# A change to a kernel

A Trainium2 kernel in raw Bass. Each change is traced through the code before it is run; then its result is given, and at the end why.

## The inputs

From the reference program:

~~~python
D_MODEL = 1024
BATCH = 1
SEQ = 256
DEPTH = 1
HEAD_DIM = 64
A_GROUPS = 4
A_WIDTH = A_GROUPS * HEAD_DIM
CHUNK = 128
B_HEADS = 6
B_WIDTH = B_HEADS * HEAD_DIM
DIL_PAIRS = ((128, 1), (512, 4), (2048, 16))
C_HEADS_PER_GROUP = 2
C_GROUPS = len(DIL_PAIRS)
C_HEADS = C_GROUPS * C_HEADS_PER_GROUP
C_WIDTH = C_HEADS * HEAD_DIM
C_DILATIONS = tuple(d for (w, d) in DIL_PAIRS for _ in range(C_HEADS_PER_GROUP))
N_OFFSETS = DIL_PAIRS[0][0] // DIL_PAIRS[0][1] + 1
MIX_WIDTH = A_WIDTH + B_WIDTH + C_WIDTH
IN_WIDTH = 2 * A_WIDTH + 3 * B_WIDTH + 3 * C_WIDTH
Q_BLOCK = 128
D_FF = 2816
CONV_WIDTH = 3
ROPE_THETA = 10000.0
EPS = 1e-6
N_MOD = 6
DEPTH_2 = 2
GRID_W = 64
N_HEADS = 16
N_KV_HEADS = 4
HEAD_DIM_2 = D_MODEL // N_HEADS
GROUP = N_HEADS // N_KV_HEADS
ATTN_QKV = N_HEADS * HEAD_DIM_2 + 2 * N_KV_HEADS * HEAD_DIM_2
GLA_HEADS = 4
GLA_DK = D_MODEL // 2 // GLA_HEADS
GLA_DV = D_MODEL // GLA_HEADS
GLA_QK = GLA_HEADS * GLA_DK
GLA_V = GLA_HEADS * GLA_DV
def setup_inputs(seed=0):
    out = dict(first_inputs(seed))
    for name, value in second_inputs(seed + 1).items():
        if name != "x":
            out[name + "_2"] = value
    return out
def setup_inputs(seed=0):
    import zlib
    import numpy as np
    out = dict(_drawn_inputs(seed))
    spreads = {}
    factors = {'g_sgu': 3.627,
     'conv_b': 2.971,
     'attn_q_norm_2': 8.0,
     'attn_k_norm_2': 6.744,
     'gla_b_gate_2': 3.091,
     'gla_out_norm_2': 3.114}
    for name, (base, spread) in spreads.items():
        noise = np.random.default_rng([zlib.crc32(name.encode()), seed]).standard_normal(out[name].shape)
        drawn = base * np.exp(spread * noise) if base else spread * noise
        out[name] = __import__('jax').numpy.asarray(drawn.astype(out[name].dtype))
    for name, factor in factors.items():
        out[name] = (out[name] * factor).astype(out[name].dtype)
    return out
~~~

## The kernel

This version passes the check below. Parts that the changes do not touch are left out, as marked.

~~~python
from contextlib import ExitStack
import numpy as np
import concourse.bass as bass
from concourse import mybir
ALU = mybir.AluOpType
ACT = mybir.ActivationFunctionType
AX = mybir.AxisListType
F32 = mybir.dt.float32
F32R = mybir.dt.float32r
P = 128
D = 1024
S = 256
KT = D // P
TT = S // P
# ... lines 15 to 20 left out
CHUNK = KT * S
RAW_SLOTS = 4
SPLIT_SLOTS = 3
# ... lines 24 to 33 left out
FIRST_CHUNKS = 4
# ... lines 35 to 50 left out
ROWS = [
# ... lines 52 to 87 left out
    out["after"], out["twice"] = np.tile(k > q, (1, TT)), np.tile(1.0 + (k == q), (1, TT))
# ... lines 89 to 95 left out
def weight_stream():
    ada = [("ada", p, q) for p in range(2, 6) for q in range(4)]
# ... lines 98 to 117 left out
    return s
STREAM = weight_stream()
LOAD_OF = {key: n for n, key in enumerate(STREAM)}
SPLITS = [key for key in STREAM if key[0] != "ada"]
# ... lines 122 to 136 stand in the diff
             7: [("win_a", 4), ("win_a", 5), ("v_norm",), ("stick_b", 0), ("stick_b", 1), ("high_in", 9)],
             8: [("gate_mix",), ("mod", 2), ("low_in", 9), ("stick_a", 2), ("stick_a", 3), ("high_in", 10)],
             9: [("stick_a", 4), ("stick_b", 2), ("win_b",), ("stick_b", 3), ("stick_a", 5)],
             10: [("stick_b", 4), ("stick_b", 5), ("win_c", 0), ("win_c", 1), ("split", 1, 0), ("split", 1, 1),
                  ("stick_c", 0), ("win_c", 2), ("win_c", 3), ("win_d", 0), ("stick_c", 1), ("split", 1, 2),
                  ("win_c", 4), ("win_c", 5), ("win_d", 1), ("split", 1, 3), ("stick_c", 2), ("mod", 3),
                  ("win_d", 2), ("split", 1, 4), ("split", 1, 5), ("split", 1, 6), ("split", 1, 7)]}
    for n in range(FIRST_CHUNKS, 11):
# ... lines 145 to 216 left out
def build(nc, a, out, known):
    marks, banks, counts, sems = {}, {}, {}, {}
    ctx = ExitStack()
    with ctx:
# ... lines 221 to 226 left out
        def mark(name, *event, by=1):
            counts[name] = counts.get(name, 0) + by
            assert (name, *event) not in marks, (name, event)
            marks[(name, *event)] = (name, counts[name])
            return sem(name), by
        def same(event, as_event):
            assert event not in marks, event
            marks[event] = marks[as_event]
        def at(*event):
            name, value = (event[0], 1) if known is None else known[0][event]
            return sem(name), value
        raw = sb("raw", [P, RAW_SLOTS, CHUNK])
        w_hi = sb("w_hi", [P, SPLIT_SLOTS, CHUNK], F32R)
        w_lo = sb("w_lo", [P, SPLIT_SLOTS, CHUNK], F32R)
        const = sb("const", [P, CONST_COLS])
        rows = sb("rows", [P, len(ROWS), P])
        cols = sb("cols", [P, N_COLS])
        mod = sb("mod", [P, 48])
        gain = sb("gain", [P, 4, KT])
        c_rep = sb("c_rep", [P, KT, 32])
        ada = sb("ada", [P, 2, D])
        x_t = sb("x_t", [P, KT, S])
        h_hi = sb("h_hi", [P, KT, S], F32R)
        h_lo = sb("h_lo", [P, KT, S], F32R)
        y_t = sb("y_t", [P, KT, S])
        rstd = sb("rstd", [P, S])
# ... lines 253 to 256 left out
        rstd_x = sb("rstd_x", [P, S])
# ... lines 258 to 262 left out
        small = sb("small", [P, P])
# ... lines 264 to 267 left out
        def cst(name):
            o, w = CONST_AT[name]
            return const[:, o:o + w]
        def col(name, i=0, n=1):
            return cols[:, COL_AT[name] + i:COL_AT[name] + i + n]
# ... lines 273 to 280 left out
        def take(pe, *job):
            if job[0] == "in":
                b = IN_BANKS[ring["chunks"] % len(IN_BANKS)]
                ring["chunks"] += 1
            else:
                b = ring["set"][ring["n"] % len(ring["set"])]
                ring["n"] += 1
            if b in ring["last"]:
                pe.wait_ge(*evacuated(*ring["last"][b]))
            ring["last"][b] = job
            banks[job] = b
            return psum[b]
        def first_sum(n, m):
            return psum[n][:, m * S:(m + 1) * S]
        def bank(*job):
            return psum[0 if known is None else known[1][job]]
# ... lines 297 to 325 left out
        pair = area(0, 4).rearrange("p (b t) s -> p b t s", b=2)
        gla_sq, mid = work[:, 4:8, :], small[:, 0:4].rearrange("p (n t) -> p n t", n=2)
        g_last = ada[:, 1, :]
        w_gate = ada[:, 0, :].rearrange("p (n e) -> p n e", n=2)
# ... lines 330 to 335 stand in the diff
            o = 16 * (t % 2) + 4 * first
            return small[:, o:o + 4]
        def wview(buf, slot, kt):
            return buf[:, slot, :].rearrange("p (k c) -> p k c", k=kt)
# ... lines 340 to 353 left out
            o = j * 3 * S + n * S + m * P if n < 3 else QK + j * S + m * P
            return buf[:, slot, o:o + P]
        def early_home(p, q):
            o = 8 * (2 * (q - 2) + 1 - p) * S
            return arena[:, o:o + CHUNK].rearrange("p (k c) -> p k c", k=KT)
        def landed(n):
            return at(f"raw_landed{n % RAW_SLOTS}", n)
        block = ctx.enter_context(nc.Block())
        @block.sync
        def _(sp):
            def column_chunk(w, c0, n=S):
                return w[:, c0:c0 + n].rearrange("(k p) c -> p k c", p=P)
            def row_chunk(w, r0):
                return w[r0:r0 + S, :].rearrange("(k p) c -> p k c", p=P)
            def sources(key):
                kind, n = key[0], key[-1]
                if kind == "ada" and key[1] < 2:
                    return [(0, column_chunk(a["w_ada"][0], key[1] * D + n * S))], KT
                if kind == "ada":
# ... lines 373 to 399 left out
            def load_rows(j):
                at_row = 0
                for name, n in ROWS[j].items():
                    if name in ("q_norm", "k_norm"):
                        g = a[f"attn_{name}_2"]
                        for e in range(2):
                            sp.dma_start(rows[at_row:at_row + 1, j, e * HD:(e + 1) * HD], g)\
                                .then_inc(*mark(f"rows{j}_landed", name, e, by=16))
                    else:
                        if name == "b_gate":
                            v = a["gla_b_gate_2"][0]
                        elif name.startswith("conv_w"):
                            v = a["conv_w"][0, int(name[-1]):int(name[-1]) + 1]
                        else:
                            v = a[{"norm_mix": "norm_mix_2", "norm_mlp": "norm_mlp_2",
                                   "out_norm": "gla_out_norm_2"}.get(name, name)]
                        v = v.rearrange("(n p) -> n p", p=P) if len(v.shape) == 1 else \
                            v.rearrange("o (n p) -> (o n) p", p=P)
                        sp.dma_start(rows[at_row:at_row + n, j, :], v)\
                            .then_inc(*mark(f"rows{j}_landed", name, by=16))
                    at_row += n
            def load_const(part):
                o, n = CONST_PARTS[part]
                sp.dma_start(const[:, o:o + n], a["const"][:, o:o + n]).then_inc(*mark(f"{part}_landed", 0, by=16))
            def load_positions():
                sp.dma_start(pos_i[:, :], a["positions"].broadcast_to([P, S])).then_inc(*mark("pos_landed", 0, by=16))
            def load_mixers():
                load_const("more_const")
                sp.wait_ge(*at("ada_added", 1, 2))
                sp.dma_start(w_sp_r, a["w_sp"][0].rearrange("g t s -> t g s")).then_inc(*mark("w_sp_landed", 0, by=16))
            def load_b_sp():
                for g in range(4):
                    sp.dma_start(b_sp_b[64 * (g % 2):64 * (g % 2) + 64, g // 2, :],
                                 a["b_sp"][0, g:g + 1, :].broadcast_to([64, P])).then_inc(*mark("b_sp_landed", g, by=16))
            def load_early(q):
                for p in (1, 0):
# ... lines 436 to 442 stand in the diff
                       LOAD_OF[("gate", 4)]: lambda: load_const("late_const")}
            load_rows(0)
            load_const("const")
            for n, key in enumerate(STREAM):
                if n in between:
                    between[n]()
                if n >= RAW_SLOTS:
                    old = STREAM[n - RAW_SLOTS]
                    if old[0] == "ada":
                        sp.wait_ge(*at("ada_added", *old[1:]))
                    else:
                        sp.wait_ge(*at("w_lo", SPLIT_OF[old]))
                slot = n % RAW_SLOTS
# ... lines 456 to 464 stand in the diff
                    w = a["attn_w_o_2"][0][:, c0:c0 + 512].rearrange("(t e j p) c -> t e p j c", t=2, e=2, j=4)
                    for e in range(2):
                        event = (n,) if e else (n, "part", e)
                        sp.dma_start(wview(raw, slot, 4)[HD * e:HD * e + HD, :, :], w[t, e])\
                            .then_inc(*mark(f"raw_landed{slot}", *event, by=16))
                    continue
                parts, kt = sources(key)
                for j, (c0, src) in enumerate(parts):
                    dst = wview(raw, slot, kt)[:, :, c0:c0 + src.shape[2]]
                    event = (n,) if j == len(parts) - 1 else (n, "part", j)
                    sp.dma_start(dst, src).then_inc(*mark(f"raw_landed{slot}", *event, by=16))
            for t in range(TT):
                sp.wait_ge(*at("y_right", t))
                sp.dma_start(out[0, t * P:(t + 1) * P, 512:D], y_rows[:, t, 512:D])\
                    .then_inc(*mark("out_landed", t, by=16))
# ... lines 480 to 482 left out
        def _(act):
            done = {"hi": 0}
            def weights_upto(n):
# ... lines 486 to 497 stand in the diff
                        act.activation(chunk(w_hi, m % SPLIT_SLOTS, SPLITS[m]), chunk_raw(r % RAW_SLOTS, SPLITS[m]),
                                       ACT.Copy).then_inc(*mark("w_hi", m))
                    done["hi"] += 1
            def ahead(key):
                weights_upto(SPLIT_OF[key] + SPLIT_SLOTS - 1)
            def high(idx, k, src, func=ACT.Copy, **kw):
# ... lines 504 to 507 left out
                elif idx == 7 or idx == 8:
                    if k == 4 and idx == 7:
                        act.wait_ge(*at("chunk_used", SPLIT_OF[LAST_USE[6]]))
                    if k in (4, 6) and idx == 8:
                        act.wait_ge(*at("chunk_used", SPLIT_OF[("gla_out", k // 2)]))
                elif k == 0 and idx > 0:
                    act.wait_ge(*at("chunk_used", SPLIT_OF[LAST_USE[idx - 1]]))
# ... lines 515 to 518 left out
            def unscaled(i):
                for k in range(KT):
                    act.wait_ge(*at("x_new", X_OF_NORM[i], k))
                    high(SET_OF_NORM[i], k, x_t[:, k, :], ACT.Identity, scale=norm_gain(i)[:, k:k + 1])
            def squares(i, n):
                for k in (2 * n, 2 * n + 1):
                    act.wait_ge(*at("x_new", X_OF_NORM.get(i, i), k))
                    act.activation(work[:, k, :], x_t[:, k, :], ACT.Square).then_inc(*mark("square", i, k))
            def quarters(i):
                act.wait_ge(*at("job", "quarter", i))
                n = 2 if i == 2 else 1
                act.activation(work[:, 0:n, :].rearrange("p n s -> p (n s)"), bank("quarter", i)[:, 0:n * S], ACT.Copy)\
                    .then_inc(*mark("act_read", "quarter", i))
            def sums():
                act.wait_ge(*at("job", "sum", 2))
# ... lines 534 to 536 left out
                act.activation(spare[:, 0, :], rstd[:, :], ACT.Exp, scale=-1.0).then_inc(*mark("first_squared", 0))
                act.wait_ge(*at("dve_read", "sum", 2))
# ... lines 539 to 541 left out
                act.activation(rstd_x[:, :], spare[:, 1, :], ACT.Exp, scale=-0.5).then_inc(*mark("rstd_both", 3))
                act.activation(rstd[:, :], rstd[:, :], ACT.Exp, scale=-0.5).then_inc(*mark("first_rstd", 0))
            def total(i):
                act.wait_ge(*at("job", "sum", i))
                act.activation(rstd[:, :], bank("sum", i)[:, 0:S], ACT.Ln, scale=1.0 / (32 * D), bias=cst("eps"))\
                    .then_inc(*mark("act_read", "sum", i))
                act.wait_ge(*at("act_read", "sum", i))
                act.activation(rstd[:, :], rstd[:, :], ACT.Exp, scale=-0.5).then_inc(*mark("rstd", i))
            def copy(job, dst, func=ACT.Copy, **kw):
                act.wait_ge(*at("job", *job))
# ... lines 552 to 561 stand in the diff
                    if p > 1:
                        act.wait_ge(*(at("job", "mod", p - 2, 3) if p < 4 else at("job", "mod", p - 2)))
                    act.activation(ada[:, p % 2, 0:512], bank("ada", p)[:, :], ACT.Copy).then_inc(*mark("act_read", "ada", p))
            def part(p, q):
# ... lines 566 to 585 stand in the diff
            def round_first(n):
                weights_upto(n)
            def first(q):
                act.wait_ge(*at("dve_read", "mod", 0, q))
                for k in (2 * q, 2 * q + 1):
                    act.wait_ge(*at("normed", 0, k))
                    high(0, k, y_t[:, k, :], ACT.Identity, bias=mod[:, k:k + 1])
            def scaled(i):
                for k in range(KT):
                    act.wait_ge(*at("normed", i, k))
                    high(SET_OF_NORM[i], k, y_t[:, k, :], ACT.Identity, bias=mod[:, 24 * i + k:24 * i + k + 1])
            def evict(n):
                act.wait_ge(*at("job", "in", n, 1))
                for m in range(2):
                    t = 2 * n + m
                    dst, scale = (cqk[:, t, :], 0.125 if t < 3 else 1.0) if n < 3 else (bq_t[:, t - 6, :], 0.125)
                    act.activation(dst, first_sum(n, m), ACT.Copy, scale=scale).then_inc(*mark("act_read", "in", n, m))
            def take_in(n):
                for m in range(2):
                    job = ("in", n, m)
                    t = 2 * n + m
                    if n == IN_U:
                        act.wait_ge(*at("job", "w_sp", 0))
# ... lines 609 to 625 left out
            def v_norm():
# ... lines 627 to 630 left out
                act.activation(small[:, 8:16], small[:, 8:16], ACT.Exp, scale=-0.5).then_inc(*mark("v_rstd", 0))
# ... lines 632 to 641 left out
            def win_a(h):
# ... lines 643 to 645 left out
                for q in range(TT):
                    pr = win_p(h)[:, 0:P] if q == 0 else win_p(h)[:, P:SP3]
                    act.activation(pr, pr, ACT.Exp, bias=small[:, 32 + 2 * h + q:33 + 2 * h + q],
                                   accum_out=small[:, 48 + 2 * h + q:49 + 2 * h + q]).then_inc(*mark("win_exp", h, q))
# ... lines 650 to 657 left out
            def ff_up(i):
# ... lines 659 to 664 left out
                for f in range(2):
# ... lines 666 to 668 left out
                    act.activation(ff_g[:, f, :], bank("gate", i, f)[:, 0:S], ACT.Identity,
                                   scale=col("conv_w2", 2 * i + f), bias=col("conv_b", 2 * i + f))\
                        .then_inc(*mark("ff_newest", "gate", i, f))
                ahead(("val", i))
                for f in range(2):
# ... lines 674 to 676 left out
                    act.activation(ff_v[:, f, :], bank("val", i, f)[:, 0:S], ACT.Identity,
                                   scale=col("conv_w2", 22 + 2 * i + f), bias=col("conv_b", 22 + 2 * i + f))\
# ... lines 679 to 726 left out
            def att_exps(t):
# ... lines 728 to 730 left out
                for n in range(2):
                    for q in range(TT):
                        j = TT * n + q
                        act.activation(att_p[:, 2 * (t % 2) + n, q, :], bank("att", t, n)[:, q * S:(q + 1) * S], ACT.Exp,
                                       scale=q_mean[:, q, 2 * t + n:2 * t + n + 1], bias=pair_small(t, 1)[:, j:j + 1],
                                       accum_out=pair_small(t, 2)[:, j:j + 1])\
# ... lines 737 to 782 left out
            def gate(h):
# ... lines 784 to 786 left out
                for n in range(2):
                    act.activation(work[:, n, :], bank("logit", h)[:, n * S:(n + 1) * S], ACT.Abs,
                                   bias=col("b_gate", 4 * n + h)).then_inc(*mark("gate_abs", h, n))
# ... lines 790 to 797 left out
                act.activation(qe[:, h, :, :], work[:, 6:8, :], ACT.Exp, scale=1.0 / 16).then_inc(*mark("decay", h, 0))
                act.activation(ke[:, h, :, :], work[:, 6:8, :], ACT.Exp, scale=-1.0 / 16).then_inc(*mark("decay", h, 1))
            def mix(h):
# ... lines 801 to 803 left out
                act.activation(pair[:, h % 2, :, :], bank("pair_fwd", h)[:, :].rearrange("p (t s) -> p t s", t=TT),
                               ACT.Copy).then_inc(*mark("act_read", "pair_fwd", h))
# ... lines 806 to 812 left out
            def head_root(h):
# ... lines 814 to 816 left out
                act.activation(work[:, h, :], bank("gla_sum", h)[:, 0:S], ACT.Ln, scale=1.0 / S, bias=cst("eps"))\
                    .then_inc(*mark("act_read", "gla_sum", h))
                act.wait_ge(*at("act_read", "gla_sum", h))
                act.activation(work[:, h, :], work[:, h, :], ACT.Exp, scale=-0.5).then_inc(*mark("gla_rstd", h))
            def down_rows(i):
                ahead(("mlp_out", 1, i))
            def finish():
                act.wait_ge(*at("w_lo", len(SPLITS) - 1))
                for t in range(TT):
                    for half in range(2):
                        act.wait_ge(*at("summed", "mlp_out", 1, t, half))
                        act.activation(y_t[:, 2 * half:2 * half + 2, :].rearrange("p n s -> p (n s)"),
                                       sum_rows(t, half)[:, :], ACT.Square,
                                       accum_out=small[:, 64 + 2 * half + t:65 + 2 * half + t])\
# ... lines 831 to 833 left out
                    act.activation(small[:, 70 + t:71 + t], small[:, 66 + t:67 + t], ACT.Ln, scale=1.0 / D,
                                   bias=small[:, 68 + t:69 + t]).then_inc(*mark("last_log", t))
                    act.wait_ge(*at("last_log", t))
                    act.activation(small[:, 72 + t:73 + t], small[:, 70 + t:71 + t], ACT.Exp, scale=-0.5)\
                        .then_inc(*mark("last_rstd", t))
                    act.wait_ge(*at("last_rstd", t))
                    act.wait_ge(*at("weighted", t, 0))
                    act.activation(y_rows[:, t, 0:512], weighted[:, t, 0:512], ACT.Identity, scale=small[:, 72 + t:73 + t])\
                        .then_inc(*mark("y_left", t))
# ... lines 843 to 849 stand in the diff
                     "project": project, "high_of": high_of, "ff_up": ff_up, "down": down, "qkv": qkv, "q_a": q_a,
                     "sums": sums, "k_a": k_a, "k_b": k_b, "values": values, "q_scale": q_scale, "att_exps": att_exps, "att_turned": att_turned,
                     "high_y": high_y, "mlp_up": mlp_up, "mlp_act": mlp_act, "gla": gla, "gla_in": gla_in, "gate": gate, "mix": mix,
                     "mixed": mixed, "down_rows": down_rows, "head_root": head_root, "finish": finish}
            for step in schedule():
                if step[0] in steps:
                    steps[step[0]](*step[1:])
        @block.vector
        def _(dve):
            done = {"lo": 0}
            def weights_lo_upto(n):
                while done["lo"] <= min(n, len(SPLITS) - 1):
# ... lines 862 to 864 left out
                    dve.wait_ge(*landed(r))
                    dve.wait_ge(*at("w_hi", m))
                    if key[0] == "rows_in":
# ... lines 868 to 871 left out
                        dve.tensor_tensor(w_lo[:, m % SPLIT_SLOTS, QK:CHUNK], raw[:, r % RAW_SLOTS, QK:CHUNK],
                                          w_hi[:, m % SPLIT_SLOTS, QK:CHUNK].bitcast(F32), ALU.subtract).then_inc(*mark("w_lo", m))
# ... lines 874 to 914 left out
            def sums():
                dve.wait_ge(*at("first_squared", 0))
                dve.tensor_tensor(spare[:, 1, :], bank("sum", 2)[:, S:2 * S], spare[:, 0, :], ALU.mult)\
                    .then_inc(*mark("dve_read", "sum", 2))
                dve.wait_ge(*at("log_second", 0))
                dve.tensor_tensor(spare[:, 1, :], spare[:, 0, :], rstd[:, :], ALU.add).then_inc(*mark("log_both", 0))
            def rescale(n):
                dve.wait_ge(*at("first_rstd", 0))
                for k in (2 * n, 2 * n + 1):
                    dve.scalar_tensor_tensor(out=x_t[:, k, :], in0=x_t[:, k, :], scalar=col("g_final", k),
                                             in1=rstd[:, :], op0=ALU.mult, op1=ALU.mult).then_inc(*mark("x_new", 3, k))
            def r_cols(i):
                dve.wait_ge(*at("job", "r_cols", i))
                dve.tensor_copy(r_col[:, :], bank("r_cols", i)[:, 0:TT]).then_inc(*mark("dve_read", "r_cols", i))
                if i == 3:
# ... lines 930 to 933 left out
                    dve.reciprocal(r_eps[:, TT:2 * TT], r_eps[:, 0:TT]).then_inc(*mark("r_eps", 1))
            def columns(j):
                dve.wait_ge(*at("job", "rows", j))
                o = COL_AT[next(iter(ROWS[j]))]
                n = sum(ROWS[j].values())
                dve.tensor_copy(cols[:, o:o + n], bank("rows", j)[:, 0:n]).then_inc(*mark("dve_read", "rows", j))
# ... lines 940 to 947 stand in the diff
                    for k in (2 * j, 2 * j + 1):
                        same(("x_new", 0, k), ("dve_read", "x", j))
            def angles():
# ... lines 951 to 954 left out
                dve.tensor_scalar(angle[:, 4, :], angle[:, 0, :], cst("inv_freq"), None, ALU.mult)\
# ... lines 956 to 960 left out
                dve.tensor_scalar(angle[:, 5, :], angle[:, 5, :], -MAGIC, None, ALU.add).then_inc(*mark("reduce", 3))
# ... lines 962 to 974 left out
            def mask_w_sp():
                dve.wait_ge(*at("more_const_landed", 0))
                for g in range(4):
                    dve.wait_ge(*at("job", "w_sp", 0))
                    dve.tensor_tensor(w_sp_t[:, g, :], bank("w_sp", 0)[:, g * P:(g + 1) * P], cst("upto"), ALU.mult)\
                        .then_inc(*(mark("dve_read", "w_sp", 0) if g == 3 else mark("w_sp_masked", g)))
            def modulation(p, q=None):
                if q is not None:
                    dve.wait_ge(*at("job", "mod", p, q))
                    o = KT * p + 2 * q
                    groups = bank("mod", p, q)[:, 0:S:32].rearrange("p (b g) -> p b g", g=4)
                    dve.tensor_reduce(mod[:, o:o + 2], groups, AX.X, ALU.add).then_inc(*mark("mod_summed", p, q))
                    dve.wait_ge(*at("mod_summed", p, q))
                    dve.wait_ge(*at("cols", 1))
                    dve.tensor_tensor(mod[:, o:o + 2], mod[:, o:o + 2], col("b_ada", o, 2), ALU.add)\
                        .then_inc(*mark("dve_read", "mod", p, q))
                    return
                dve.wait_ge(*at("job", "mod", p))
                sums = mod[:, KT * p:KT * p + KT].rearrange("p (h b) -> p b h", h=2)
                bias = col("b_ada", KT * p, KT).rearrange("p (h b) -> p b h", h=2)
                groups = bank("mod", p)[:, 0:512:32].rearrange("p (b k h) -> p b h k", k=2, h=2)
                dve.tensor_reduce(sums, groups, AX.X, ALU.add).then_inc(*mark("mod_summed", p))
                dve.wait_ge(*at("mod_summed", p))
                dve.tensor_tensor(sums, sums, bias, ALU.add).then_inc(*mark("dve_read", "mod", p))
            def gains(n, q=0):
                if n == 0:
                    dve.wait_ge(*at("dve_read", "mod", 1, q))
                    k = slice(2 * q, 2 * q + 2)
                    dve.scalar_tensor_tensor(out=gain[:, 0, k], in0=mod[:, KT + 2 * q:KT + 2 * q + 2], scalar=1.0,
                                             in1=col("g_mix", 2 * q, 2), op0=ALU.add, op1=ALU.mult)\
                        .then_inc(*mark("gains", 0, q))
                elif n == 1:
                    dve.wait_ge(*at("dve_read", "mod", 2))
                    dve.tensor_scalar(gain[:, 2, :], mod[:, 16:24], 1.0, None, ALU.add).then_inc(*mark("gains", 1))
                elif n == 2:
                    dve.wait_ge(*at("dve_read", "mod", 4))
                    dve.scalar_tensor_tensor(out=gain[:, 1, :], in0=mod[:, 32:40], scalar=1.0,
                                             in1=col("g_ffn", 0, KT), op0=ALU.add, op1=ALU.mult)\
                        .then_inc(*mark("gains", 2))
                else:
                    dve.wait_ge(*at("dve_read", "mod", 5))
                    dve.tensor_scalar(gain[:, 3, :], mod[:, 40:48], 1.0, None, ALU.add).then_inc(*mark("gains", 3))
                    dve.wait_ge(*at("gains", 3))
            def normed(i, k):
                dve.scalar_tensor_tensor(out=y_t[:, k, :], in0=x_t[:, k, :], scalar=gain[:, i, k:k + 1],
                                         in1=rstd[:, :], op0=ALU.mult, op1=ALU.mult).then_inc(*mark("normed", i, k))
            def quarter_normed(i, q):
                dve.wait_ge(*at("rstd", i))
                dve.wait_ge(*at("gains", i, q))
                for k in (2 * q, 2 * q + 1):
# ... lines 1025 to 1031 stand in the diff
                    .then_inc(*mark("w_hi_half", m))
            def round_low(n):
                if n < FIRST_CHUNKS:
                    dve.wait_ge(*at("w_hi_half", n))
                weights_lo_upto(n)
            def low_of_scaled(i, k):
                dve.wait_ge(*at("high", SET_OF_NORM[i], k))
                dve.scalar_tensor_tensor(out=h_lo[:, k, :], in0=y_t[:, k, :], scalar=mod[:, 24 * i + k:24 * i + k + 1],
                                         in1=h_hi[:, k, :].bitcast(F32), op0=ALU.add, op1=ALU.subtract)\
                    .then_inc(*mark("low", SET_OF_NORM[i], k))
            def first(q):
                for k in (2 * q, 2 * q + 1):
                    low_of_scaled(0, k)
            def scaled(i):
                dve.wait_ge(*at("rstd", i))
                dve.wait_ge(*at("gains", 2 * i))
                for k in range(KT + 1):
                    if k < KT:
                        normed(i, k)
                    if k > 0:
                        low_of_scaled(i, k - 1)
            def rope(n):
                angle_of = lambda j: angle[:, j:j + 1, :].broadcast_to([P, 2, S])
                both = cqk[:, 2 * n:2 * n + 2, :]
# ... lines 1056 to 1063 stand in the diff
                dve.tensor_tensor(work[:, 0:2, :], both, angle_of(1), ALU.mult).then_inc(*mark("rope_cos", n))
                dve.wait_ge(*at("rope_swapped", n))
                dve.tensor_tensor(work[:, 2:4, :], work[:, 2:4, :], angle_of(0), ALU.mult).then_inc(*mark("rope_sin", n))
                dve.wait_ge(*at("rope_sin", n))
                for m in range(2):
                    t = 2 * n + m
                    dst = cq_t[:, t, :] if t < 3 else ck_t[:, t - 3, :]
                    dve.tensor_tensor(dst, work[:, m, :], work[:, 2 + m, :], ALU.add).then_inc(*mark("roped", n, m))
            def v_norm():
                dve.wait_ge(*at("act_read", "in", IN_V, 1))
# ... lines 1074 to 1083 left out
            def gate_mix():
                dve.wait_ge(*at("b_sp_landed", 3))
                for m in range(2):
                    dve.wait_ge(*at("job", "gated", m))
                    if m == 0:
                        dve.wait_ge(*at("low", 0, KT - 1))
                        dve.wait_ge(*at("act_read", "in", IN_U, 1))
                    dve.scalar_tensor_tensor(out=blocks3(work[:, 4 + m, :]), in0=blocks3(bank("gated", m)[:, 0:S]),
                                             scalar=col("g_sgu", m),
                                             in1=b_sp_b[:, m:m + 1, :].broadcast_to([P, TT, P]),
                                             op0=ALU.mult, op1=ALU.add).then_inc(*mark("dve_read", "gated", m))
# ... lines 1095 to 1101 left out
            def stick_a(h):
                dve.wait_ge(*at("stick_act", h, 2))
                dve.scalar_tensor_tensor(out=stick(h), in0=bank("stick", h)[:, 0:SP3], scalar=0.0, in1=stick(h),
                                         op0=ALU.max, op1=ALU.add).then_inc(*mark("stick_soft", h))
# ... lines 1106 to 1128 left out
            def win_b():
# ... lines 1130 to 1133 left out
                spread = lambda ap: ap.rearrange("p (o x) -> p o x", o=1).broadcast_to([P, 3, 4])
# ... lines 1135 to 1399 left out
            def head_gate(j):
                dve.wait_ge(*at("gla_gate", j))
                dve.wait_ge(*at("head_normed", j))
                dve.tensor_tensor(y_t[:, j, :], y_t[:, j, :], gr[:, j, :], ALU.mult).then_inc(*mark("full", 7, j))
# ... lines 1404 to 1418 left out
            steps = {"setup": setup, "rows": columns, "angles": angles, "w_sp": mask_w_sp, "in": take_in, "down": down, "qkv": qkv,
# ... lines 1420 to 1427 left out
            for step in schedule():
                if step[0] in steps:
                    steps[step[0]](*step[1:])
        @block.tensor
        def _(pe):
            seen = set()
            def operand(idx, k):
                if (idx, k) not in seen:
                    seen.add((idx, k))
# ... lines 1437 to 1445 stand in the diff
            def used(key, event):
                same(("chunk_used", SPLIT_OF[key]), event)
            def high_by_both(dst, high, both, start):
                pe.matmul(dst, high, both[0], start=start, stop=False, skip_group_check=True)
                return pe.matmul(dst, high, both[1], start=False, stop=False, skip_group_check=True)
            def both_by_high(dst, both, high, start):
                pe.matmul(dst, both[0], high, start=start, stop=False, skip_group_check=True)
                return pe.matmul(dst, both[1], high, start=False, stop=False, skip_group_check=True)
# ... lines 1454 to 1496 left out
            def turn_rows(j):
                n = sum(ROWS[j].values())
                last = list(ROWS[j])[-1]
                pe.wait_ge(*(at(f"rows{j}_landed", last, 1) if last == "k_norm" else at(f"rows{j}_landed", last)))
                pe.transpose(take(pe, "rows", j)[:, 0:n], rows[0:n, j, :], cst("ident")[0:n, 0:n])\
                    .then_inc(*mark("job", "rows", j))
            def setup():
                pe.wait_ge(*at("const_landed", 0))
                turn_rows(0)
            def turn_x():
                pe.wait_ge(*at("x_landed", 0))
                for j in range(4):
                    dst = take(pe, "x", j)
                    for kk in range(2):
                        for t in range(TT):
                            k = 2 * j + kk
# ... lines 1513 to 1518 stand in the diff
                for g in range(4):
                    ins = pe.transpose(dst[:, g * P:(g + 1) * P], w_sp_r[:, g, :], cst("ident"))
                ins.then_inc(*mark("job", "w_sp", 0))
            def ada_step(p, q):
                r = LOAD_OF[("ada", p, q)]
# ... lines 1524 to 1529 left out
                pe.wait_ge(*landed(r))
# ... lines 1531 to 1537 left out
            def part(p, q):
# ... lines 1539 to 1542 left out
                else:
                    pe.wait_ge(*at("c_act", 0))
                ring["last"][ADA_BANK] = ("ada", p, q)
                banks[("ada", p, q)] = ADA_BANK
                pe.wait_ge(*(at(f"early{p}{q}_landed", 0) if q >= 2 else landed(r)))
# ... lines 1548 to 1553 left out
            def modulation(p, q=None):
                job = ("mod", p) if q is None else ("mod", p, q)
                pe.wait_ge(*at("act_read", "ada", *job[1:]))
                dst = take(pe, *job)
                first, n = (0, 4) if q is None else (q * S, 2)
                for b in range(n):
                    ins = pe.transpose(dst[:, b * P:(b + 1) * P], ada[:, p % 2, first + b * P:first + (b + 1) * P], cst("ident"))
                ins.then_inc(*mark("job", *job))
            def rows_high(q, j, half=None):
                slot, k = weights(("rows_in", q)), 2 * q + j
                if k == 0:
# ... lines 1565 to 1570 stand in the diff
                        ring["last"][n] = ("in", n, 1)
                    for m in range(2):
                        high_by_both(first_sum(n, m), row_tile(w_hi, slot, j, n, m), (h_hi[:, k, :], h_lo[:, k, :]),
                                     k == 0 and m == 0)
            def rows_low(q, half):
                key = ("rows_in", q)
# ... lines 1577 to 1593 left out
            def gate_mix():
                pe.wait_ge(*at("v_normed", 0))
                pe.wait_ge(*at("dve_read", "w_sp", 0))
# ... lines 1597 to 1604 left out
            def stick_a(h):
                if h % 2:
                    return
                pe.wait_ge(*at("act_read", "in", 5, 1))
# ... lines 1609 to 1788 left out
            def heads_out(q, half):
# ... lines 1790 to 1793 left out
                def high_part(o):
                    b = 4 + o // 2
                    first = q < 2 and half == 0 and o % 2 == 0
# ... lines 1797 to 1840 left out
            def quarters(i):
# ... lines 1842 to 1853 left out
            def sums():
                pe.wait_ge(*at("act_read", "quarter", 2))
                dst = take(pe, "sum", 2)
                for n in range(2):
                    ins = pe.matmul(dst[:, n * S:(n + 1) * S], cst("ones"), work[:, n, :], start=True, stop=True,
                                    skip_group_check=True)
                ins.then_inc(*mark("job", "sum", 2))
            def total(i):
# ... lines 1862 to 1907 left out
            def att_o(t):
# ... lines 1909 to 1911 left out
                for n in range(2):
                    g = 2 * (t // 4) + n
                    for k in range(TT):
                        ins = pe.matmul(dst[HD * n:HD * n + HD, 0:S], v2[:, k, g * HD:g * HD + HD],
                                        att_pt[:, 2 * (t % 2) + n, k, :], start=(k == 0), stop=(k == TT - 1),
                                        skip_group_check=True)
# ... lines 1918 to 1952 left out
            def mixed(h):
                pe.wait_ge(*at("paired", h))
                pe.wait_ge(*at("act_read", "gla", 8, 1))
                for m in range(2):
                    dst = take(pe, "gla_o", h, m)
# ... lines 1958 to 1961 left out
            def head_sum(h):
                dst = take(pe, "gla_sum", h)[:, 0:S]
                for m in range(2):
# ... lines 1965 to 1971 stand in the diff
                     "gate_mix": gate_mix, "stick_a": stick_a, "stick_b": stick_b, "stick_c": stick_c,
                     "win_a": win_a, "win_c": win_c, "win_d": win_d, "project": project, "ff_up": ff_up,
                     "mlp_up": mlp_up, "down": down, "reserve": reserve, "heads_out": heads_out, "add_down": add_down,
                     "qkv": qkv, "q_b": q_b, "k_b": k_b,
                     "sums": sums, "quarters": quarters, "total": total, "r_cols": r_cols, "att_a": att_a, "att_b": att_b, "att_o": att_o,
                     "gla": gla, "logits": logits, "mix": mix, "mixed": mixed, "head_sum": head_sum,
                     "down_rows": down_rows, "x_rows": x_into_sums}
            for step in schedule():
                if step[0] in steps:
# ... lines 1981 to 2000 left out
~~~

## The check

Each version is built for the chip and then run in the instruction-level simulator with its race detector on. The run must end, and the outputs must be finite and agree with the reference within bounds. A version can fail by a data race, a semaphore race, a deadlock, NaN or inf, wrong values, a read of memory that it has not written, or a refusal by the build. The simulator fills memory that was never written with NaN and refuses most reads of bytes that still belong to an earlier tile.

## Change 1, to the kernel above

~~~diff
--- before.py
+++ after.py
@@ -122,15 +122,15 @@
 SPLIT_OF = {key: n for n, key in enumerate(SPLITS)}
 def schedule():
     ada = [("ada", p, q) for p in range(2, 6) for q in range(4)]
-    s = [("setup",), ("turn_x",), ("root", 0), ("part", 1, 0), ("quarters", 0), ("rows", 1), ("mod", 1, 0), ("gains", 0, 0),
-         ("total", 0), ("part", 0, 0), ("normed", 0, 0), ("mod", 0, 0), ("round", 0), ("first", 0), ("round_low", 0)]
+    s = [("setup",), ("row_squares",), ("turn_x",), ("row_root",), ("part", 1, 0), ("spread",), ("rows", 1), ("mod", 1, 0), ("gains", 0, 0),
+         ("part", 0, 0), ("normed", 0, 0), ("mod", 0, 0), ("first", 0), ("round", 0), ("round_low", 0)]
     for q in range(1, 4):
-        s += [("part", 1, q), ("rows_high", q - 1, 0), ("part", 0, q), ("mod", 1, q), ("gains", 0, q), ("normed", 0, q),
+        s += [("rows_high", 0, 0), ("part", 1, 1)] if q == 1 else [("part", 1, q), ("rows_high", q - 1, 0)]
+        s += [("part", 0, q), ("mod", 1, q), ("gains", 0, q), ("normed", 0, q),
               ("rows_high", q - 1, 1, 0), ("mod", 0, q), ("rows_high", q - 1, 1, 1), ("round", q), ("first", q), ("rows_low", q - 1, 0), ("rows_low", q - 1, 1),
               ("round_low", q)]
-        s += {1: [("angles",)], 2: [("sines",)], 3: [("round", 4), ("round_low", 4)]}[q]
     s += [("rows_high", 3, 0), ("rows_high", 3, 1), ("rows_low", 3, 0), ("rows_low", 3, 1),
-          ("evict", 0), ("evict", 1), ("rope", 0), ("round", 5), ("evict", 2), ("evict", 3)]
+          ("angles",), ("round", 4), ("sines",), ("round_low", 4), ("evict", 0), ("evict", 1), ("rope", 0), ("round", 5), ("evict", 2), ("evict", 3)]
     extra = {4: [("rope", 1), ("rope", 2), ("w_sp",), ("rows", 2), ("rows", 3), ("rows", 4)],
              5: [("win_a", 0), ("win_a", 1)],
              6: [("win_a", 2), ("win_a", 3), ("stick_a", 0), ("stick_a", 1)],
@@ -330,6 +330,7 @@
         x_rows = work[:, :, :].rearrange("p n s -> p (n s)").rearrange("p (t c) -> p t c", t=TT)
         y_rows = raw[:, 0:2, 0:D]
         weighted = x_rows
+        rstd_diag = rstd_x[:, :].rearrange("p (t c) -> p t c", t=TT)
         def sum_rows(t, half):
             return psum[4 + 2 * t + half]
         def pair_small(t, first):
@@ -436,7 +437,7 @@
                     sp.dma_start(early_home(p, q), column_chunk(a["w_ada"][0], p * D + q * S))\
                         .then_inc(*mark(f"early{p}{q}_landed", 0, by=16))
             between = {LOAD_OF[("rows_in", 2)]: lambda: load_early(2), LOAD_OF[("rows_in", 3)]: lambda: load_early(3),
-                       LOAD_OF[("ada", 0, 0)]: lambda: load_rows(1), LOAD_OF[("ada", 0, 1)]: load_positions,
+                       LOAD_OF[("ada", 0, 0)]: lambda: load_rows(1), LOAD_OF[("in", 4)]: load_positions,
                        LOAD_OF[("in", 4)] + 1: load_mixers, LOAD_OF[("in", 5)]: lambda: load_rows(2),
                        LOAD_OF[("in", 5)] + 1: lambda: load_rows(3), LOAD_OF[("in", 5)] + 2: lambda: load_rows(4),
                        LOAD_OF[("in", 6)] + 1: load_b_sp,
@@ -456,9 +457,9 @@
                 if key[0] == "rows_in":
                     for j, (c0, cols_n, o) in enumerate(((IN_COLS[0], 3 * S, 0), (IN_COLS[FIRST_CHUNKS - 1], S, QK))):
                         dst = raw[:, slot, o:o + 2 * cols_n].rearrange("p (k c) -> p k c", k=2)
-                        event = (n,) if j else (n, "part", j)
+                        event = (f"raw_landed{slot}", n) if j else (f"banded_landed{key[1]}", 0)
                         sp.dma_start(dst, row_chunk(a["w_in"][0][:, c0:c0 + cols_n], key[1] * S))\
-                            .then_inc(*mark(f"raw_landed{slot}", *event, by=16))
+                            .then_inc(*mark(*event, by=16))
                     continue
                 if key[0] == "wo":
                     t, c0 = key[1] // 2, 512 * (key[1] % 2)
@@ -486,12 +487,13 @@
                 while done["hi"] <= min(n, len(SPLITS) - 1):
                     m = done["hi"]
                     r = LOAD_OF[SPLITS[m]]
-                    act.wait_ge(*landed(r))
+                    act.wait_ge(*(at(f"banded_landed{SPLITS[m][1]}", 0) if SPLITS[m][0] == "rows_in" else landed(r)))
                     if m >= SPLIT_SLOTS:
                         act.wait_ge(*at("chunk_used", m - SPLIT_SLOTS))
                     if SPLITS[m][0] == "rows_in":
                         act.activation(banded(w_hi, m % SPLIT_SLOTS)[:, :, :, 0, :],
                                        banded_raw(r % RAW_SLOTS)[:, :, :, 0, :], ACT.Copy).then_inc(*mark("w_hi_banded", m))
+                        act.wait_ge(*landed(r))
                         act.activation(w_hi[:, m % SPLIT_SLOTS, QK:CHUNK], raw[:, r % RAW_SLOTS, QK:CHUNK], ACT.Copy)\
                             .then_inc(*mark("w_hi", m))
                     else:
@@ -552,10 +554,27 @@
                 act.activation(dst, bank(*job)[:, 0:S], func, **kw).then_inc(*mark("act_read", *job))
             def setup():
                 act.dma_start(x_rows, a["x"][0].rearrange("(t p) c -> p t c", p=P)).then_inc(*mark("x_landed", 0, by=16))
+                act.preload_act_table_set("natural_log_exp_and_others")
                 act.wait_ge(*at("cols", 0))
-                act.activation(c_rep[:, :, :], col("c", 0, KT).rearrange("p (k o) -> p k o", o=1).broadcast_to([P, KT, 32]),
-                               ACT.Silu).then_inc(*mark("c_act", 0))
-                act.preload_act_table_set("natural_log_exp_and_others")
+                act.activation(small[:, 8:16], col("c", 0, KT), ACT.Exp, scale=-1.0).then_inc(*mark("c_exp", 0))
+            def row_squares():
+                act.wait_ge(*at("x_landed", 0))
+                for t in range(TT):
+                    act.activation(y_t[:, 4 * t:4 * t + 4, :].rearrange("p n s -> p (n s)"), x_rows[:, t, :], ACT.Square,
+                                   accum_out=small[:, t:t + 1]).then_inc(*mark("row_square", t))
+            def row_root():
+                act.wait_ge(*at("row_square", 1))
+                act.activation(small[:, 2:4], small[:, 0:2], ACT.Ln, scale=1.0 / D, bias=cst("eps")).then_inc(*mark("row_log", 0))
+                act.wait_ge(*at("row_log", 0))
+                act.activation(small[:, 4:6], small[:, 2:4], ACT.Exp, scale=-0.5).then_inc(*mark("row_rstd", 0))
+                act.wait_ge(*at("row_rstd", 0))
+                for t in range(TT):
+                    act.activation(rstd_diag[:, t, :], cst("ident"), ACT.Identity, scale=small[:, 4 + t:5 + t])\
+                        .then_inc(*mark("row_diag", t))
+            def spread():
+                act.wait_ge(*at("job", "spread", 0))
+                act.activation(rstd[:, :], bank("spread", 0)[:, 0:S], ACT.Copy).then_inc(*mark("act_read", "spread", 0))
+                same(("rstd", 0), ("act_read", "spread", 0))
             def ada_sums(p, q):
                 if q == 3:
                     act.wait_ge(*at("ada_added", p, 3))
@@ -566,20 +585,11 @@
                 act.wait_ge(*at("ada_added", p, q))
                 act.activation(ada[:, p, q * S:q * S + S], bank("ada", p, q)[:, 0:S], ACT.Copy)\
                     .then_inc(*mark("act_read", "ada", p, q))
-            def turn_x():
-                for j in range(0, 4, 2):
-                    act.wait_ge(*at("job", "x", j))
-                    act.activation(x_t[:, 2 * j:2 * j + 2, :], bank("x", j)[:, :].rearrange("p (k s) -> p k s", k=2),
-                                   ACT.Copy).then_inc(*mark("act_read", "x", j))
-                    for k in (2 * j, 2 * j + 1):
-                        same(("x_new", 0, k), ("act_read", "x", j))
             def sines():
                 for j in range(2):
                     act.wait_ge(*at("angle", j))
                     act.activation(angle[:, j, :], angle[:, 2 + j, :], ACT.Sin).then_inc(*mark("sine", j))
             def root(i):
-                if i == 0:
-                    act.wait_ge(*at("job", "x", 3))
                 for k in range(KT):
                     act.wait_ge(*at("x_new", i, k))
                     act.activation(work[:, k, :], x_t[:, k, :], ACT.Square).then_inc(*mark("square", i, k))
@@ -843,7 +853,7 @@
                     act.wait_ge(*at("y_left", t))
                     act.dma_start(out[0, t * P:(t + 1) * P, 0:512], y_rows[:, t, 0:512])\
                         .then_inc(*mark("out_left_landed", t, by=16))
-            steps = {"setup": setup, "ada": ada_sums, "turn_x": turn_x, "sines": sines, "root": root, "round": round_first, "part": part, "evict": evict, "first": first, "scaled": scaled,
+            steps = {"setup": setup, "ada": ada_sums, "row_squares": row_squares, "row_root": row_root, "spread": spread, "sines": sines, "root": root, "round": round_first, "part": part, "evict": evict, "first": first, "scaled": scaled,
                      "split": split, "silu": silu, "unscaled": unscaled,
                      "squares": squares, "quarters": quarters, "total": total, "in": take_in, "high_in": high_in, "v_norm": v_norm,
                      "stick_a": stick_a, "stick_b": stick_b, "win_a": win_a, "win_b": win_b, "win_c": win_c,
@@ -940,8 +950,15 @@
                 same(("cols", j), ("dve_read", "rows", j))
             def setup():
                 columns(0)
+                dve.wait_ge(*at("c_exp", 0))
+                dve.tensor_scalar(small[:, 16:24], small[:, 8:16], 1.0, None, ALU.add).then_inc(*mark("c_sum", 0))
+                dve.wait_ge(*at("c_sum", 0))
+                dve.reciprocal(small[:, 24:32], small[:, 16:24]).then_inc(*mark("c_sigmoid", 0))
+                dve.wait_ge(*at("c_sigmoid", 0))
+                wide = lambda v: v.rearrange("p (k o) -> p k o", o=1).broadcast_to([P, KT, 32])
+                dve.tensor_tensor(c_rep[:, :, :], wide(col("c", 0, KT)), wide(small[:, 24:32]), ALU.mult).then_inc(*mark("c_act", 0))
             def turn_x():
-                for j in range(1, 4, 2):
+                for j in range(4):
                     dve.wait_ge(*at("job", "x", j))
                     dve.tensor_copy(x_t[:, 2 * j:2 * j + 2, :], bank("x", j)[:, :].rearrange("p (k s) -> p k s", k=2))\
                         .then_inc(*mark("dve_read", "x", j))
@@ -1025,7 +1042,7 @@
                     normed(i, k)
             def round_half(q):
                 r, m = LOAD_OF[("rows_in", q)], SPLIT_OF[("rows_in", q)]
-                dve.wait_ge(*landed(r))
+                dve.wait_ge(*at(f"banded_landed{q}", 0))
                 if m >= SPLIT_SLOTS:
                     dve.wait_ge(*at("chunk_used", m - SPLIT_SLOTS))
                 dve.tensor_copy(banded(w_hi, m % SPLIT_SLOTS)[:, :, :, 1, :], banded_raw(r % RAW_SLOTS)[:, :, :, 1, :])\
@@ -1056,8 +1073,8 @@
                 dve.wait_ge(*at("act_read", "in", n, 1))
                 if n == 0:
                     dve.wait_ge(*at("sine", 1))
-                    dve.wait_ge(*at("square", 0, KT - 1))
-                    dve.wait_ge(*at("job", "sum", 0))
+                    dve.wait_ge(*at("row_square", 1))
+                    dve.wait_ge(*at("job", "x", 3))
                 else:
                     dve.wait_ge(*at("roped", n - 1, 1))
                 dve.stream_shuffle(work[:, 2:4, :], both, SWAPPED).then_inc(*mark("rope_swapped", n))
@@ -1437,9 +1454,11 @@
                     pe.wait_ge(*at("low", idx, k))
             def weights(key):
                 n = SPLIT_OF[key]
-                pe.wait_ge(*at("w_hi", n))
                 if key[0] == "rows_in":
+                    pe.wait_ge(*at("w_hi_banded", n))
                     pe.wait_ge(*at("w_hi_half", n))
+                else:
+                    pe.wait_ge(*at("w_hi", n))
                 return n % SPLIT_SLOTS
             def low_weights(key):
                 pe.wait_ge(*at("w_lo", SPLIT_OF[key]))
@@ -1513,6 +1532,13 @@
                             ins = pe.transpose(dst[:, kk * S + t * P:kk * S + t * P + P],
                                                x_rows[:, t, k * P:k * P + P], cst("ident"))
                     ins.then_inc(*mark("job", "x", j))
+            def spread():
+                dst = take(pe, "spread", 0)
+                for t in range(TT):
+                    pe.wait_ge(*at("row_diag", t))
+                    ins = pe.matmul(dst[:, t * P:t * P + P], cst("ones"), rstd_diag[:, t, :], start=True, stop=True,
+                                    skip_group_check=True)
+                ins.then_inc(*mark("job", "spread", 0))
             def turn_w_sp():
                 pe.wait_ge(*at("w_sp_landed", 0))
                 dst = take(pe, "w_sp", 0)
@@ -1565,6 +1591,8 @@
                     ring["set"] = range(FIRST_CHUNKS, ADA_BANK)
                 operand(0, k)
                 for n in range(FIRST_CHUNKS) if half is None else (2 * half, 2 * half + 1):
+                    if n == FIRST_CHUNKS - 1:
+                        pe.wait_ge(*at("w_hi", SPLIT_OF[("rows_in", q)]))
                     if k == 0:
                         if n in ring["last"]:
                             pe.wait_ge(*evacuated(*ring["last"][n]))
@@ -1965,7 +1993,7 @@
                     pe.wait_ge(*at("gla_square", h, m))
                     ins = pe.matmul(dst, cst("ones"), gla_sq[:, 2 * (h % 2) + m, :], start=(m == 0), stop=(m == 1))
                 ins.then_inc(*mark("job", "gla_sum", h))
-            steps = {"setup": setup, "rows": turn_rows, "turn_x": turn_x, "w_sp": turn_w_sp, "ada": ada_step, "part": part, "rows_high": rows_high,
+            steps = {"setup": setup, "rows": turn_rows, "turn_x": turn_x, "spread": spread, "w_sp": turn_w_sp, "ada": ada_step, "part": part, "rows_high": rows_high,
                      "rows_low": rows_low,
                      "mod": modulation,
                      "in": take_in,
~~~

### Trace

1. Inventory, in diff order.
- `schedule`: adds `row_squares`, `row_root`, `spread`; drops `root 0`, `quarters 0`, `total 0`; swaps `first 0` and `round 0`; puts `rows_high(0,0)` ahead of `part(1,1)`; moves `angles`, `sines`, `round 4`, `round_low 4` behind the rows loop.
- `rstd_diag`: a [P,2,128] view of `rstd_x`.
- SP: positions load moves to `LOAD_OF[("in", 4)]`; the first DMA of each `rows_in` signals `banded_landed{q}`.
- ACT `weights_upto`: waits `banded_landed`, then `landed(r)` before the QK part.
- ACT: `c_exp` in `small[:,8:16]`; three new steps; `turn_x` removed.
- DVE: sigmoid of `c` in `small[:,16:32]` and `c_rep`; all four x copies; `round_half` and `rope` waits changed.
- PE: `weights` waits changed, `spread` added, `w_hi` wait added for n == 3.

2. Arithmetic of the new rstd. `x_rows[:, t, :]` is [P,1024], token t*128+p on partition p. `y_t[:, 4*t:4*t+4, :]` is also 4*256 = 1024 columns. The sums land in `small[:,0:2]`; Ln with `scale=1.0 / D` and eps, then Exp with -0.5, gives rstd in columns 4:6. Identity times that column makes a diagonal, and ones.T times the diagonal puts rstd[t*128+c] in column c on every partition. Are the ones equal to 1? `head_root` divides a ones-sum over 256 channels by S=256, so yes. The two matmuls fill columns 0:128 and 128:256 of one bank, each with `start=True`; neither accumulates, and the Trainium skill's PSUM page says the start flag clears bits, not data.

3. Are `eps`, `ident` and `ones` loaded? ACT waits `cols 0`, which follows DVE, which follows PE's transpose after `const_landed`. The removed total(0) needed eps at the same stage, before `more_const` was issued by SP. The constants are in the first part, as far as the printed order shows.

4. ACT ordering in the new steps. `row_square` counts 1, 2; `row_root` waits event 1, value 2. `row_log`, `row_rstd` are each waited on. `row_diag` counts 1, 2, and PE waits 1 then 2. `spread` on ACT waits the PE job, copies to `rstd`, and `same` aliases `("rstd", 0)` to that `act_read` event. With total(0) gone from the schedule no second `("rstd", 0)` is marked, so the assert holds.

5. Start-up cycle? ACT `setup` waits `cols 0`; DVE `columns(0)` supplies it before DVE waits `c_exp`. DVE then forms `c_act`; PE `part(1,0)` waits for it. PE has already done setup and turn_x, whose x jobs DVE copies after setup. ACT reaches row_squares and row_root needing only `x_landed`, then `part(1,0)`, then `spread`. No cycle.

6. The sigmoid. exp(-c), plus 1, reciprocal, times c equals silu(c). Columns 8:16, 16:24, 24:32 are disjoint from 0:6. Every DVE result is waited on before the next operation reads it. `col("c")` is ordered through `cols 0` → ACT → `c_exp` → DVE. The broadcast shape [P,8,32] matches `c_rep`. The operands are SBUF tensors starting at partition 0.

7. DVE normed(0,k) reads `x_t` written by DVE `turn_x`. Formerly rstd depended on squares of `x_t`; now it depends only on `x_rows`. The Trainium skill's VectorE page states that same-engine read-after-write is not safe without a semaphore. Does any wait still cover it? `gains(0,0)` has `dve.wait_ge(*at("dve_read", "mod", 1, q))`. The `dve_read` counter is rows0 = 1, x0..x3 = 2..5, rows1 = 6, mod(1,0) = 7; a wait for 7 requires every x copy's increment. That line closes it.

8. `y_t`: ACT scratch writes against DVE normed writes. Normed waits `rstd 0`, which follows row_square 2 through row_root, PE and spread. Ordered.

9. `work`: rope 0 writes `work[:, 2:4]` and `work[:, 0:2]`. The earlier accesses are the x DMA, ACT row_squares and PE turn_x. Its new waits `row_square 1` and `job x 3` cover both readers. The old quarter copy into `work[:,0:1]` is no longer scheduled.

10. Split landing. For q=0 the first DMA covers banded columns 0:QK = 6*256 = 1536 and increments `banded_landed0` to 16; the second covers 1536:2048 and increments `raw_landed{slot}` once under event (n). ACT banded half 0 and DVE half 1 wait `banded_landed`; the QK copy waits `landed(r)`. Does `w_lo` read banded raw after only `landed(r)`? It also waits `w_hi` m, incremented by ACT after its banded wait, and DVE's own `round_half` waited earlier. Slot reuse still waits `w_lo` of the old chunk.

11. PE weights. `row_tile` for n < 3 ends at 3*S + 2*S + P + P = 1536, inside the banded part. Only n = 3 reads QK, and the new wait on `w_hi` stands before its matmuls. For j=1, half 0 gives n 0,1; half 1 gives 2,3 with the wait; half 0 of `rows_high(q,0)` is the `half is None` form over all four, since its signature is (q, j, half). `rows_low` waits `w_lo`, which follows `w_hi`.

12. Reordered first trip. ACT: first 0 (needs normed and mod 0 0 from DVE), round 0. DVE: normed, mod, first 0 (needs ACT high), round half, round_low. PE: `rows_high(0,0)` needs these except round_low, then part(1,1). A cycle would need the load of rows_in 0 to wait on ada(1,1); with four raw slots that needs it at least four places after that load. The stream body is left out, and nothing printed shows such a distance.

13. Moved angles. Positions are issued before in 4's slot wait. Earlier SP waits concern loads at least four places before the preceding entry, released by PE and DVE steps ahead of `angles`. ACT `round 4` waits chunk_used 1, done in rows_low 1, then sines wait angle; DVE does `angles`, then round_low 4, then rope 0 after `sine 1`. The between keys remain distinct by the printed names. The declaration of `pos_i` and any alias of it are left out, so that lifetime cannot be checked.

14. Banks. `take(pe, "spread", 0)` replaces the quarter job, and sum 0 disappears; every x bank is now read by DVE under `dve_read`. The body of `evacuated` is left out; its jobs all have exactly one reader mark.

15. Weighing. The riskiest access is normed's read of `x_t` after the rstd chain lost it; the cumulative `dve_read` wait in gains closes it. The n = 3 wait closes the split landing. What remains unseen is a possible alias of the moved positions buffer or a leftover wait on a removed event. The forecast is a pass.

Verdict before the run: it passes the check (chance of passing: 82 in 100).

### Result

The version passed the check.

## Why change 1 passed

A near version failed with a semaphore race:

~~~text
SemaphoreRace: Activation (I-453) waits for semaphore $105 raw_landed2 >= 16, which can be met by SP (I-61) (incremented it to 16) and also by SP (I-62) (incremented it to 32): on hardware the wait may pass after either.
~~~

From that version to this one:

~~~diff
--- before.py
+++ after.py
@@ -360,6 +360,4 @@
         def landed(n):
             return at(f"raw_landed{n % RAW_SLOTS}", n)
-        def banded_landed(n):
-            return at(f"raw_landed{n % RAW_SLOTS}", n, "part", 0)
         block = ctx.enter_context(nc.Block())
         @block.sync
@@ -460,7 +458,7 @@
                     for j, (c0, cols_n, o) in enumerate(((IN_COLS[0], 3 * S, 0), (IN_COLS[FIRST_CHUNKS - 1], S, QK))):
                         dst = raw[:, slot, o:o + 2 * cols_n].rearrange("p (k c) -> p k c", k=2)
-                        event = (n,) if j else (n, "part", j)
+                        event = (f"raw_landed{slot}", n) if j else (f"banded_landed{key[1]}", 0)
                         sp.dma_start(dst, row_chunk(a["w_in"][0][:, c0:c0 + cols_n], key[1] * S))\
-                            .then_inc(*mark(f"raw_landed{slot}", *event, by=16))
+                            .then_inc(*mark(*event, by=16))
                     continue
                 if key[0] == "wo":
@@ -490,5 +488,5 @@
                     m = done["hi"]
                     r = LOAD_OF[SPLITS[m]]
-                    act.wait_ge(*(banded_landed(r) if SPLITS[m][0] == "rows_in" else landed(r)))
+                    act.wait_ge(*(at(f"banded_landed{SPLITS[m][1]}", 0) if SPLITS[m][0] == "rows_in" else landed(r)))
                     if m >= SPLIT_SLOTS:
                         act.wait_ge(*at("chunk_used", m - SPLIT_SLOTS))
@@ -1045,5 +1043,5 @@
             def round_half(q):
                 r, m = LOAD_OF[("rows_in", q)], SPLIT_OF[("rows_in", q)]
-                dve.wait_ge(*banded_landed(r))
+                dve.wait_ge(*at(f"banded_landed{q}", 0))
                 if m >= SPLIT_SLOTS:
                     dve.wait_ge(*at("chunk_used", m - SPLIT_SLOTS))
~~~

The place most likely to break is the split landing of a `rows_in` chunk. ACT and DVE now start on the banded columns 0:1536 while a second SP DMA of the same chunk may still be in flight.

In the near version both DMAs counted on one semaphore: the first raised `raw_landed2` to 16, the second to 32, and ACT (I-453) waited for >= 16. The message says either I-61 or I-62 can meet that wait; likely they are the banded and QK DMAs of one chunk. The deciding rule is in the message, and the Trainium skill's DMA page agrees: completion is not FIFO per issuing engine, and two DMAs in flight that share a semaphore can fill each other's count.

This version marks the first DMA as `(f"banded_landed{key[1]}", 0)`, a semaphore per chunk that only one DMA increments. ACT's `weights_upto` and DVE's `round_half` wait on that name. The QK columns 1536:2048 are read only after `act.wait_ge(*landed(r))`, and PE takes n = 3 only after `w_hi`. Before the change the shared semaphore was safe because the printed waits used `landed(r)`, the slot's count after both DMAs of the chunk (32 where the chunk is the slot's first load).

On a chip. No chip run of this version is shown, and a pass in the simulator leaves that open.

The trace in hindsight. Step 10 decided it: it records that `banded_landed0` goes to 16 and that the QK DMA increments `raw_landed{slot}` once. It does not ask whether a shared semaphore could be met by either DMA, the fault of the near version, and step 15 ranks the `x_t` read higher.

Step 12 is false in "at least four places after that load": SP waits on `STREAM[n - RAW_SLOTS]`, so ada(1,1) would have to stand at least four places before it. The pass settles the doubt about that cycle, and for the simulator the `pos_i` lifetime.

Step 7's count of 7 recounts correctly. Steps 3, 12, 13 and 14 lean on left-out lines (constant parts, stream, `pos_i`, `evacuated`).

To carry over. When a change lets a consumer start after the first of two DMAs that are in flight together, check that the first has a semaphore that the second does not increment; an intermediate value of a shared count does not say which DMA landed.
